# Opening projection rewritten as a flat work list with its first weight and x fetches issued ahead, and the weight split separated from its DMA

A Trainium2 kernel in Tile, reviewed for correctness before it was run.

## The reference

~~~python
import math
import jax, jax.numpy as jnp
from jax import lax
import numpy as np
D_MODEL = 2048
BATCH = 1
SEQ = 256
DEPTH = 1
N_BRANCH = 4
BR_WIDTH = 512
LRU_BLOCKS = 8
LRU_BLOCK = BR_WIDTH // LRU_BLOCKS
LRU_CONV = 4
LRU_C = 8.0
ATT_GROUPS = ((128, 1), (512, 4), (2048, 16))
ATT_HEADS_PER_GROUP = 4
ATT_HEAD_DIM = BR_WIDTH // ATT_HEADS_PER_GROUP
ATT_HEADS = len(ATT_GROUPS) * ATT_HEADS_PER_GROUP
ATT_QKV = ATT_HEADS * ATT_HEAD_DIM
ATT_SPAN = 128
N_BUCKETS = 32
MAX_DISTANCE = 2048
NEG_INF = -1e30
RWKV_HEAD = 64
RWKV_HEADS = BR_WIDTH // RWKV_HEAD
DECAY_RANK = 64
ICLR_RANK = 64
RWKV_GN_EPS = 64e-5
RWKV_SHIFT_W = 3 * BR_WIDTH + DECAY_RANK + ICLR_RANK
CONF_KERNEL = 31
LN_EPS = 1e-5
ALPHA = (2.0 * DEPTH) ** 0.25
BETA = (8.0 * DEPTH) ** -0.25
IN_SPLITS = (
    BR_WIDTH, BR_WIDTH,
    ATT_QKV, ATT_QKV, ATT_QKV, BR_WIDTH,
    BR_WIDTH, BR_WIDTH, BR_WIDTH, DECAY_RANK, ICLR_RANK, BR_WIDTH,
    BR_WIDTH, BR_WIDTH, BR_WIDTH,
    N_BRANCH * D_MODEL,
)
D_IN = sum(IN_SPLITS)
kernel_name = 'hybrid_rglru_dilattn_rwkv7_conformer_deepnorm'
def _layernorm(x, g, b, eps=LN_EPS):
    xf = x.astype(jnp.float32)
    mu = xf.mean(-1, keepdims=True)
    var = jnp.square(xf - mu).mean(-1, keepdims=True)
    return ((xf - mu) * lax.rsqrt(var + eps) * g + b).astype(x.dtype)
def _causal_depthwise_conv(x, w, b):
    width, ch = w.shape
    y = lax.conv_general_dilated(x, w[:, None, :], window_strides=(1,), padding=[(width - 1, 0)],
                                 dimension_numbers=('NWC', 'WIO', 'NWC'), feature_group_count=ch)
    return y + b
def _linear_scan(a, b):
    def op(c1, c2):
        a1, b1 = c1
        a2, b2 = c2
        return a1 * a2, a2 * b1 + b2
    _, h = lax.associative_scan(op, (a, b), axis=1)
    return h
def _rwkv7_scan(r, w, k, v, a, b):
    bsz, _, nh, n = r.shape
    def step(state, inp):
        r_t, w_t, k_t, v_t, a_t, b_t = inp
        sa = jnp.einsum('bhij,bhj->bhi', state, a_t)
        state = state * w_t[:, :, None, :] + sa[..., :, None] * b_t[:, :, None, :] + v_t[..., :, None] * k_t[:, :, None, :]
        return state, jnp.einsum('bhij,bhj->bhi', state, r_t)
    xs = tuple(jnp.moveaxis(t, 1, 0) for t in (r, w, k, v, a, b))
    s0 = jnp.zeros((bsz, nh, n, n), jnp.float32)
    _, ys = lax.scan(step, s0, xs)
    return jnp.moveaxis(ys, 0, 1)
def _t5_bucket(dist):
    max_exact = N_BUCKETS // 2
    large = max_exact + (np.log(np.maximum(dist, 1) / max_exact) / math.log(MAX_DISTANCE / max_exact)
                         * (N_BUCKETS - max_exact)).astype(np.int32)
    large = np.minimum(large, N_BUCKETS - 1)
    return np.where(dist < max_exact, dist, large).astype(np.int32)
def _group_bias(table, dilation):
    qi = np.arange(ATT_SPAN)[:, None]
    kj = np.arange(2 * ATT_SPAN)[None, :]
    dist = qi + ATT_SPAN - kj
    valid = (dist >= 0) & (dist <= ATT_SPAN)
    bucket = _t5_bucket(np.clip(dist, 0, ATT_SPAN) * dilation)
    bias = jnp.where(valid[..., None], table[bucket].astype(jnp.float32), NEG_INF)
    return jnp.transpose(bias, (0, 2, 1))
def _dilated_window_attention(q, k, v, bias, dilation):
    bsz, s, h, dh = q.shape
    m_rows = s // dilation
    nb = -(-m_rows // ATT_SPAN)
    mp = nb * ATT_SPAN
    def to_res(t):
        t = jnp.transpose(t.reshape(bsz, m_rows, dilation, h, dh), (0, 2, 1, 3, 4))
        t = jnp.pad(t, ((0, 0), (0, 0), (0, mp - m_rows), (0, 0), (0, 0)))
        return t.reshape(bsz, dilation, nb, ATT_SPAN, h, dh)
    def with_prev(t):
        prev = jnp.pad(t, ((0, 0), (0, 0), (1, 0), (0, 0), (0, 0), (0, 0)))[:, :, :-1]
        return jnp.concatenate([prev, t], axis=3)
    qb = to_res(q).astype(jnp.float32)
    kw = with_prev(to_res(k)).astype(jnp.float32)
    vw = with_prev(to_res(v)).astype(jnp.float32)
    logits = jnp.einsum('brnqhd,brnkhd->brnqhk', qb, kw) * (dh ** -0.5) + bias
    first = (np.arange(nb)[:, None] == 0) & (np.arange(2 * ATT_SPAN)[None, :] < ATT_SPAN)
    logits = jnp.where(first[:, None, None, :], NEG_INF, logits)
    m = logits.max(-1)
    p = jnp.exp(logits - m[..., None])
    den = p.sum(-1)
    o = jnp.einsum('brnqhk,brnkhd->brnqhd', p, vw) / den[..., None]
    def from_res(t):
        t = t.reshape((bsz, dilation, mp) + t.shape[4:])[:, :, :m_rows]
        t = jnp.moveaxis(t, 1, 2)
        return t.reshape((bsz, s) + t.shape[3:])
    return from_res(o), from_res(m), from_res(den)
def _hybrid_layer(x, rel_bias, w_in, b_in, lru_conv_w, lru_conv_b, lru_gate_a_w, lru_gate_a_b,
                  lru_gate_x_w, lru_gate_x_b, lru_lambda, rwkv_mu, rwkv_w0, rwkv_w_up, rwkv_a0, rwkv_a_up,
                  rwkv_k_k, rwkv_k_a, rwkv_r_k, rwkv_gn_g, rwkv_gn_b, conf_dw_w, conf_dw_b, conf_ln_g,
                  conf_ln_b, w_br, w_out, ln_g, ln_b):
    bsz, s, _ = x.shape
    dt = x.dtype
    f32 = jnp.float32
    split_points = np.cumsum(IN_SPLITS)[:-1].tolist()
    h = jnp.einsum('bsd,de->bse', x, w_in) + b_in
    (a_x, a_gate, q, k, v, b_gate, c_r, c_k, c_v, c_wd, c_ad, c_gate,
     d_val, d_glu, d_gate, merge_logits) = jnp.split(h, split_points, axis=-1)
    u = _causal_depthwise_conv(a_x, lru_conv_w, lru_conv_b)
    ub = u.reshape(bsz, s, LRU_BLOCKS, LRU_BLOCK)
    gate_r = jax.nn.sigmoid(jnp.einsum('bsgi,gij->bsgj', ub, lru_gate_a_w).reshape(bsz, s, BR_WIDTH) + lru_gate_a_b)
    gate_i = jax.nn.sigmoid(jnp.einsum('bsgi,gij->bsgj', ub, lru_gate_x_w).reshape(bsz, s, BR_WIDTH) + lru_gate_x_b)
    log_a = -LRU_C * gate_r.astype(f32) * jax.nn.softplus(-lru_lambda.astype(f32))
    a_t = jnp.exp(log_a)
    mult = jnp.sqrt(-jnp.expm1(2.0 * log_a))
    y_a = _linear_scan(a_t, mult * (gate_i * u).astype(f32)).astype(dt)
    qh = q.reshape(bsz, s, ATT_HEADS, ATT_HEAD_DIM)
    kh = k.reshape(bsz, s, ATT_HEADS, ATT_HEAD_DIM)
    vh = v.reshape(bsz, s, ATT_HEADS, ATT_HEAD_DIM)
    outs, maxes, dens = [], [], []
    for g, (window, dil) in enumerate(ATT_GROUPS):
        hs = slice(g * ATT_HEADS_PER_GROUP, (g + 1) * ATT_HEADS_PER_GROUP)
        bias = _group_bias(rel_bias[:, hs], dil)
        o_g, m_g, s_g = _dilated_window_attention(qh[:, :, hs], kh[:, :, hs], vh[:, :, hs], bias, dil)
        outs.append(o_g)
        maxes.append(m_g)
        dens.append(s_g)
    m_all = jnp.stack(maxes)
    wts = jnp.exp(m_all - m_all.max(0)) * jnp.stack(dens)
    y_b = (wts[..., None] * jnp.stack(outs)).sum(0) / wts.sum(0)[..., None]
    y_b = y_b.reshape(bsz, s, BR_WIDTH).astype(dt)
    c_in = jnp.concatenate([c_r, c_k, c_v, c_wd, c_ad], axis=-1)
    c_prev = jnp.pad(c_in, ((0, 0), (1, 0), (0, 0)))[:, :-1]
    c_in = c_in + rwkv_mu * (c_prev - c_in)
    r, kx, vv, wd, ad = jnp.split(c_in, [BR_WIDTH, 2 * BR_WIDTH, 3 * BR_WIDTH, 3 * BR_WIDTH + DECAY_RANK], axis=-1)
    w_log = -jax.nn.softplus(-(rwkv_w0 + jnp.tanh(wd) @ rwkv_w_up).astype(f32)) - 0.5
    decay = jnp.exp(-jnp.exp(w_log))
    a_icl = jax.nn.sigmoid((rwkv_a0 + ad @ rwkv_a_up).astype(f32))
    def heads(t):
        return t.reshape(bsz, s, RWKV_HEADS, RWKV_HEAD)
    kxf = kx.astype(f32)
    kk = heads(kxf * rwkv_k_k)
    kk = kk / jnp.maximum(jnp.sqrt(jnp.sum(kk * kk, -1, keepdims=True)), 1e-12)
    kc = heads(kxf * (1.0 + (a_icl - 1.0) * rwkv_k_a))
    rh = heads(r.astype(f32))
    vf = heads(vv.astype(f32))
    wy = _rwkv7_scan(rh, heads(decay), kc, vf, -kk, kk * heads(a_icl))
    mu = wy.mean(-1, keepdims=True)
    var = jnp.square(wy - mu).mean(-1, keepdims=True)
    wy = ((wy - mu) * lax.rsqrt(var + RWKV_GN_EPS)).reshape(bsz, s, BR_WIDTH) * rwkv_gn_g + rwkv_gn_b
    bonus = jnp.sum(rh * kc * rwkv_r_k, -1, keepdims=True) * vf
    y_c = (wy + bonus.reshape(bsz, s, BR_WIDTH)).astype(dt)
    cu = d_val * jax.nn.sigmoid(d_glu)
    cu = _causal_depthwise_conv(cu, conf_dw_w, conf_dw_b)
    y_d = jax.nn.silu(_layernorm(cu, conf_ln_g, conf_ln_b))
    merge_g = jax.nn.sigmoid(merge_logits).reshape(bsz, s, N_BRANCH, D_MODEL)
    ys = (y_a, y_b, y_c, y_d)
    gates = (a_gate, b_gate, c_gate, d_gate)
    mixed = jnp.zeros_like(x)
    for n in range(N_BRANCH):
        mixed = mixed + merge_g[:, :, n] * jnp.einsum('bsc,cd->bsd', ys[n] * jax.nn.silu(gates[n]), w_br[n])
    out = jnp.einsum('bsd,de->bse', mixed, w_out)
    return _layernorm(ALPHA * x + out, ln_g, ln_b)
def setup_inputs(seed: int = 0) -> dict:
    key = jax.random.key(seed)
    ks = jax.random.split(key, 32)
    f32 = jnp.float32
    def nrm(k, shape, scale):
        return jax.random.normal(k, shape, f32) * scale
    def unif(k, shape, lo, hi):
        return jax.random.uniform(k, shape, f32, lo, hi)
    a_target = unif(ks[10], (DEPTH, BR_WIDTH), 0.9, 0.999)
    s_lam = a_target ** (1.0 / LRU_C)
    return {
        'x': nrm(ks[0], (BATCH, SEQ, D_MODEL), 1.0),
        'att_rel_bias': nrm(ks[1], (N_BUCKETS, ATT_HEADS), 0.1),
        'w_in': nrm(ks[2], (DEPTH, D_MODEL, D_IN), D_MODEL ** -0.5),
        'b_in': nrm(ks[3], (DEPTH, D_IN), 0.02),
        'lru_conv_w': nrm(ks[4], (DEPTH, LRU_CONV, BR_WIDTH), LRU_CONV ** -0.5),
        'lru_conv_b': nrm(ks[5], (DEPTH, BR_WIDTH), 0.02),
        'lru_gate_a_w': nrm(ks[6], (DEPTH, LRU_BLOCKS, LRU_BLOCK, LRU_BLOCK), LRU_BLOCK ** -0.5),
        'lru_gate_a_b': nrm(ks[7], (DEPTH, BR_WIDTH), 0.02),
        'lru_gate_x_w': nrm(ks[8], (DEPTH, LRU_BLOCKS, LRU_BLOCK, LRU_BLOCK), LRU_BLOCK ** -0.5),
        'lru_gate_x_b': nrm(ks[9], (DEPTH, BR_WIDTH), 0.02),
        'lru_lambda': jnp.log(s_lam) - jnp.log1p(-s_lam),
        'rwkv_mu': unif(ks[11], (DEPTH, RWKV_SHIFT_W), 0.0, 1.0),
        'rwkv_w0': jnp.linspace(-6.5, -1.5, BR_WIDTH, dtype=f32)[None, :] + nrm(ks[12], (DEPTH, BR_WIDTH), 0.1),
        'rwkv_w_up': nrm(ks[13], (DEPTH, DECAY_RANK, BR_WIDTH), 0.5 * DECAY_RANK ** -0.5),
        'rwkv_a0': nrm(ks[14], (DEPTH, BR_WIDTH), 0.1),
        'rwkv_a_up': nrm(ks[15], (DEPTH, ICLR_RANK, BR_WIDTH), 0.5 * ICLR_RANK ** -0.5),
        'rwkv_k_k': 0.85 + nrm(ks[16], (DEPTH, BR_WIDTH), 0.02),
        'rwkv_k_a': 1.0 + nrm(ks[17], (DEPTH, BR_WIDTH), 0.02),
        'rwkv_r_k': nrm(ks[18], (DEPTH, RWKV_HEADS, RWKV_HEAD), 0.1),
        'rwkv_gn_g': 1.0 + nrm(ks[19], (DEPTH, BR_WIDTH), 0.02),
        'rwkv_gn_b': nrm(ks[20], (DEPTH, BR_WIDTH), 0.02),
        'conf_dw_w': nrm(ks[21], (DEPTH, CONF_KERNEL, BR_WIDTH), CONF_KERNEL ** -0.5),
        'conf_dw_b': nrm(ks[22], (DEPTH, BR_WIDTH), 0.02),
        'conf_ln_g': 1.0 + nrm(ks[23], (DEPTH, BR_WIDTH), 0.02),
        'conf_ln_b': nrm(ks[24], (DEPTH, BR_WIDTH), 0.02),
        'w_br': nrm(ks[25], (DEPTH, N_BRANCH, BR_WIDTH, D_MODEL), BR_WIDTH ** -0.5),
        'w_out': nrm(ks[26], (DEPTH, D_MODEL, D_MODEL), BETA * D_MODEL ** -0.5),
        'ln_g': 1.0 + nrm(ks[27], (DEPTH, D_MODEL), 0.02),
        'ln_b': nrm(ks[28], (DEPTH, D_MODEL), 0.02),
    }
def reference(x, att_rel_bias, w_in, b_in, lru_conv_w, lru_conv_b, lru_gate_a_w, lru_gate_a_b,
              lru_gate_x_w, lru_gate_x_b, lru_lambda, rwkv_mu, rwkv_w0, rwkv_w_up, rwkv_a0, rwkv_a_up,
              rwkv_k_k, rwkv_k_a, rwkv_r_k, rwkv_gn_g, rwkv_gn_b, conf_dw_w, conf_dw_b, conf_ln_g,
              conf_ln_b, w_br, w_out, ln_g, ln_b):
    for l in range(DEPTH):
        x = _hybrid_layer(x, att_rel_bias, w_in[l], b_in[l], lru_conv_w[l], lru_conv_b[l], lru_gate_a_w[l],
                          lru_gate_a_b[l], lru_gate_x_w[l], lru_gate_x_b[l], lru_lambda[l], rwkv_mu[l],
                          rwkv_w0[l], rwkv_w_up[l], rwkv_a0[l], rwkv_a_up[l], rwkv_k_k[l], rwkv_k_a[l],
                          rwkv_r_k[l], rwkv_gn_g[l], rwkv_gn_b[l], conf_dw_w[l], conf_dw_b[l], conf_ln_g[l],
                          conf_ln_b[l], w_br[l], w_out[l], ln_g[l], ln_b[l])
    return x
_first_inputs = setup_inputs
def setup_inputs(seed=0):
    import zlib
    import numpy as np
    out = dict(_first_inputs(seed))
    spreads = {}
    factors = {'att_rel_bias': 200.0,
     'b_in': 3.774,
     'lru_conv_b': 35.864,
     'lru_gate_a_b': 200.0,
     'lru_gate_x_b': 200.0,
     'rwkv_w_up': 8.0,
     'rwkv_a0': 8.0,
     'rwkv_k_k': 200.0,
     'rwkv_k_a': 88.811,
     'rwkv_gn_g': 149.785,
     'rwkv_gn_b': 144.715,
     'conf_dw_b': 8.0,
     'conf_ln_g': 200.0,
     'conf_ln_b': 200.0,
     'ln_g': 22.539,
     'ln_b': 21.833,
     'lru_gate_a_w': 30.312,
     'lru_lambda': 26.872,
     'lru_conv_w': 8.0,
     'lru_gate_x_w': 8.0}
    for name, (base, spread) in spreads.items():
        noise = np.random.default_rng([zlib.crc32(name.encode()), seed]).standard_normal(out[name].shape)
        drawn = base * np.exp(spread * noise) if base else spread * noise
        out[name] = __import__('jax').numpy.asarray(drawn.astype(out[name].dtype))
    for name, factor in factors.items():
        out[name] = (out[name] * factor).astype(out[name].dtype)
    return out
_narrow_inputs = setup_inputs
def setup_inputs(seed=0):
    out = dict(_narrow_inputs(seed))
    wider = {'att_rel_bias': 12.0,
     'rwkv_k_k': 8.55,
     'rwkv_k_a': 4.13,
     'rwkv_gn_g': 4.68,
     'rwkv_gn_b': 4.68,
     'conf_ln_g': 4.85,
     'conf_ln_b': 4.72,
     'ln_g': 3.17,
     'ln_b': 3.17}
    for name, times in wider.items():
        mean = out[name].mean()
        out[name] = (mean + times * (out[name] - mean)).astype(out[name].dtype)
    return out
_drawn_inputs = setup_inputs
def setup_inputs(seed=0):
    import zlib
    import numpy as np
    out = dict(_drawn_inputs(seed))
    spreads = {}
    factors = {}
    for name, (base, spread) in spreads.items():
        noise = np.random.default_rng([zlib.crc32(name.encode()), seed]).standard_normal(out[name].shape)
        drawn = base * np.exp(spread * noise) if base else spread * noise
        out[name] = __import__('jax').numpy.asarray(drawn.astype(out[name].dtype))
    for name, factor in factors.items():
        out[name] = (out[name] * factor).astype(out[name].dtype)
    return out
~~~

## The kernel before

This version passed the check below.

Parts that the change does not touch are left out, as marked.

~~~python
import math
from collections import deque
from contextlib import ExitStack
import numpy as np
import concourse.bass as bass
import concourse.tile as tile
from concourse import mybir
from concourse._compat import with_exitstack
F32 = mybir.dt.float32
F32R = mybir.dt.float32r
AF = mybir.ActivationFunctionType
ALU = mybir.AluOpType
AX = mybir.AxisListType
PSUM = bass.MemoryType.PSUM
DRAM = bass.MemoryType.DRAM
P = 128
T = 256
DM = 2048
KT = DM // P
KP = 2
BW = 512
NJ = BW // P
CH = 64
NCH = T // CH
ALPHA = 2.0 ** 0.25
DECAY = math.exp(-0.5)
NEG = -1e30
LRU_C = 8.0
AHEAD = 400
C_AX, C_AG, C_Q, C_K, C_V, C_BG = 0, 512, 1024, 2560, 4096, 5632
C_R, C_CK, C_CV, C_WA, C_CG = 6144, 6656, 7168, 7680, 7808
C_DV, C_DL, C_DG, C_M = 8320, 8832, 9344, 9856
PK_CONV, PK_CONVB, PK_GAB, PK_GXB, PK_LAM, PK_W0, PK_A0, PK_KK, PK_KA, PK_RK = 0, 4, 5, 6, 7, 8, 9, 10, 11, 12
PK_GNG, PK_GNB, PK_DWB, PK_CG, PK_CB, PK_DW = 13, 14, 15, 16, 17, 18
N_PK = 49
CS_ID, CS_MASK, CS_SCAN, CS_HS, CS_BLK, CS_ONE, CS_X0 = 0, 128, 256, 512, 544, 672, 800
N_CS = 1312
DISTANCES = ((127, 1, 129), (3, 4, 64), (15, 16, 16))
N_HOT = 209
ONE_PASS = (0, 512), (512, 512)
TWO_PASS = (1536, 512), (1024, 512)
class Paced:
    def __init__(self, tc, engine):
        self.tc, self.engine, self.side = tc, engine, False
    def __getattr__(self, name):
        f = getattr(self.engine, name)
        def call(*a, **k):
            ins = f(*a, **k)
            if self.side:
                self.tc.keep_in_program_order(ins)
            return ins
        return call
@with_exitstack
def tile_hybrid(
    ctx, tc, x, x_t, w_in, b_col, b_row, pk, mu, gate_a, gate_x, w_up, rel, w_br, w_out, ln_g, ln_b,
    cst, bsel, hot, out,
):
    nc = tc.nc
    S, G, PE = nc.scalar, nc.gpsimd, nc.tensor
    V = Paced(tc, nc.vector)
    cp = ctx.enter_context(tc.tile_pool(name="cp", bufs=1))
    ap = ctx.enter_context(tc.tile_pool(name="ap", bufs=1))
    rp = ctx.enter_context(tc.tile_pool(name="rp", bufs=1))
    wp = ctx.enter_context(tc.tile_pool(name="wp", bufs=1))
    xp = ctx.enter_context(tc.tile_pool(name="xp", bufs=1))
    bp = ctx.enter_context(tc.tile_pool(name="bp", bufs=1))
    pss = ctx.enter_context(tc.tile_pool(name="pss", bufs=4, space=PSUM))
    psb = ctx.enter_context(tc.tile_pool(name="psb", bufs=4, space=PSUM))
    dp = ctx.enter_context(tc.tile_pool(name="dp", bufs=1, space=DRAM))
    def big(tag, bufs, name, dt=F32):
        pool = ap if tag in ("mx4", "tt") else xp if tag in ("yh", "yl") else bp
        return pool.tile([P, NJ, T], dt, tag=tag, name=name, bufs=bufs)
    def tt(name, dt=F32):
        return big("tt", 5, name, dt)
    def rk(name, dt=F32):
        return big("rk", 12, name, dt)
    def ra(name, shape, dt=F32):
        return bp.tile(shape, dt, tag="ra", name=name, bufs=6)
    def bank(name):
        return psb.tile([P, 512], F32, tag="pb", name=name)
    zero = bp.tile([P, 512], mybir.dt.bfloat16, tag="mg", name="zero", bufs=2)
    V.memset(zero, 0.0)
    idle = psb.tile([P, 512], F32, tag="pb", name="idle")
    for _ in range(9):
        PE.matmul(idle, zero[:, 0:P], zero, start=True, stop=True)
    xh = xp.tile([P, KT, T], F32R, tag="xh", name="xh")
    xl = xp.tile([P, KT, T], F32R, tag="xl", name="xl")
    xr = x_t.rearrange("(k p) t -> p k t", p=P)
    def load(t, src):
        tc.keep_in_program_order(nc.sync.dma_start(t, src))
    def load_x(k, n):
        xs = rk("xs")[:, 0:n, :]
        load(xs, xr[:, k : k + n, :])
        return xs
    def split_x(xs, k, n):
        V.tensor_copy(xh[:, k : k + n, :], xs)
        V.tensor_tensor(xl[:, k : k + n, :], xs, xh[:, k : k + n, :].bitcast(F32), op=ALU.subtract)
    bc = cp.tile([P, 141], F32, name="bc")
    cs = cp.tile([P, CS_BLK], F32, name="cs")
    sums = cp.tile([P, CS_X0 - CS_BLK], F32R, name="sums")
    pkt = cp.tile([P, NJ, N_PK], F32, name="pkt")
    mut = cp.tile([P, 13], F32, name="mut")
    upt = cp.tile([P, BW], F32, name="upt")
    bd = []
    def load_parameters():
        for _ in range(9):
            yield pause()
        load(bc, b_col)
        load(mut, mu)
        yield pause()
        load(pkt, pk)
        yield pause()
        load(upt, w_up)
        yield pause()
        load(cs, cst[:, 0:CS_BLK])
        t = rk("sums_f").rearrange("p a b -> p (a b)")[:, 0 : CS_X0 - CS_BLK]
        load(t, cst[:, CS_BLK:CS_X0])
        V.tensor_copy(sums, t)
        yield pause()
        blocks = rk("blocks")
        V.memset(blocks, 0.0)
        bd.extend((blocks[:, :, 0:P], blocks[:, :, P:T]))
        for t, src in zip(bd, (gate_a, gate_x)):
            s4 = src.rearrange("(j e) i o -> i j e o", e=2)
            load(t[0:64, :, 0:64], s4[:, :, 0, :])
            load(t[64:128, :, 64:128], s4[:, :, 1, :])
            yield pause()
    ident = cs[:, CS_ID : CS_ID + P]
    mask = cs[:, CS_MASK : CS_MASK + P]
    blk = sums[:, 0:P]
    ones = sums[:, P : 2 * P]
    scanm = cs[:, CS_SCAN : CS_SCAN + T]
    hsel = cs[:, CS_HS : CS_HS + 32]
    eps_ln = cp.tile([P, 1], F32, name="eps_ln")
    V.memset(eps_ln, 1e-5)
    eps_gn = cp.tile([P, 1], F32, name="eps_gn")
    V.memset(eps_gn, 64e-5)
    def col(i, j):
        return pkt[:, j, i : i + 1]
    def bcol(c):
        return bc[:, c // P : c // P + 1]
    side = deque()
    credit = [0.0]
    def pump(budget):
        V.side = True
        credit[0] = min(credit[0], 0.0) + budget
        while side and credit[0] > 0:
            try:
                cost = next(side[0])
                credit[0] -= cost
            except StopIteration:
                side.popleft()
        V.side = False
    def pause():
        credit[0] = 0.0
        return 1.0
    def drain():
        pump(1e12)
    def split(src, c0, n, k, nk, queue=None):
        if nk == 1:
            raw = rk("raw1").rearrange("p a b -> p (a b)")[:, 0:n].rearrange("p (k n) -> p k n", k=1)
        else:
            raw = rp.tile([P, nk, n], F32, tag="raw", name="raw", bufs=4)
        (queue or nc.sync).dma_start(raw, src[:, k : k + nk, c0 : c0 + n])
        h = wp.tile([P, nk, n], F32R, tag="wh", name="wh", bufs=3)
        l = wp.tile([P, nk, n], F32R, tag="wl", name="wl", bufs=3)
        with tc.high_priority(offset=AHEAD):
            S.copy(h, raw)
            V.tensor_tensor(l, raw, h.bitcast(F32), op=ALU.subtract)
        return h, l
    def pieces(nk, n):
        kn = KP * 512 // n
        return [(k, kn) for k in range(0, nk, kn)]
    w_in_r = w_in.rearrange("(k p) c -> p k c", p=P)
    w_br_r = w_br.rearrange("(k p) c -> p k c", p=P)
    w_out_r = w_out.rearrange("(k p) c -> p k c", p=P)
    def columns(n):
        ps = [pss.tile([P, 2, T], F32, tag="ps", name="ps") for _ in range((n // P + 1) // 2)]
        return [ps[j // 2][:, j % 2, :] for j in range(n // P)]
    def multiply(ps, h, l, k0, kn, nk, rh, rl, j0=0):
        for j in range(j0, len(ps)):
            for k in range(kn):
                kk = k0 + k
                for i, (w, r) in enumerate(((h, rh), (h, rl), (l, rh))):
                    PE.matmul(
                        ps[j],
                        w[:, k, (j - j0) * P : (j - j0 + 1) * P],
                        r[:, kk, :],
                        start=(kk == 0 and i == 0 and j % 2 == 0),
                        stop=(kk == nk - 1 and i == 2),
                        skip_group_check=True,
                    )
    def channel_major(src, nk, c0, n, rh, rl, budget):
        ps = columns(n)
        for k0, kn in pieces(nk, n):
            multiply(ps, *split(src, c0, n, k0, kn), k0, kn, nk, rh, rl)
            pump(budget * n * kn / (512 * KP))
        return ps
    def opening(cols, budget):
        pss_ = [columns(512) for _ in cols]
        for k0, kn in ((0, 1), (1, 1)) + tuple((k, KP) for k in range(2, KT, KP)):
            xs = load_x(k0, kn)
            for n, (c0, ps) in enumerate(zip(cols, pss_)):
                early = S if k0 < 2 and n == 0 else None
                if k0 == 0 and n == 0:
                    parts_ = [split(w_in_r, c0 + q * T, T, 0, 1, early) for q in range(2)]
                    split_x(xs, k0, kn)
                    for q, (h, l) in enumerate(parts_):
                        multiply(ps[0 : 2 * q + 2], h, l, 0, 1, KT, xh, xl, 2 * q)
                    continue
                h, l = split(w_in_r, c0, 512, k0, kn, early)
                if n == 0:
                    split_x(xs, k0, kn)
                multiply(ps, h, l, k0, kn, KT, xh, xl)
                pump(budget * kn / KP)
        return pss_
    def by_token(h, l):
        return [lambda k, t, a=a: a[:, k, t * P : (t + 1) * P] for a in (h, l)]
    def row(src):
        return src.rearrange("(o n) -> o n", o=1).partition_broadcast(P)
    def token_major(src, nk, c0, lh, ll, budget, n=512):
        ps = [pss.tile([P, 512], F32, tag="ps", name="ps") for _ in range(2)]
        for k0, kn in pieces(nk, n):
            h, l = split(src, c0, n, k0, kn)
            for t in range(2):
                for k in range(kn):
                    kk = k0 + k
                    for i, (a, w) in enumerate(((lh, h), (ll, h), (lh, l))):
                        PE.matmul(
                            ps[t][:, 0:n],
                            a(kk, t),
                            w[:, k, :],
                            start=(kk == 0 and i == 0),
                            stop=(kk == nk - 1 and i == 2),
                        )
            pump(budget * n * kn / (512 * KP))
        return ps
    BUD = 1300.0
    def proj(c0, n=512):
        return channel_major(w_in_r, KT, c0, n, xh, xl, BUD)
    def silu_gate(c0, name):
        ps = proj(c0)
        g = tt(name)
        for j in range(NJ):
            b = bcol(c0 + j * P)
            S.activation(g[:, j, :], ps[j], AF.Sigmoid, bias=b)
            V.scalar_tensor_tensor(g[:, j, :], ps[j], b, g[:, j, :], op0=ALU.add, op1=ALU.mult)
        return g
    def gated(y, g, name):
        h = big("yh", 1, name + "h", F32R)
        l = big("yl", 1, name + "l", F32R)
        V.tensor_tensor(g, y, g, op=ALU.mult)
        S.copy(h, g)
        V.tensor_tensor(l, g, h.bitcast(F32), op=ALU.subtract)
        return h, l
    def softplus_neg(res):
        lam = pkt[:, :, PK_LAM]
        t = [cp.tile([P, NJ], F32, name=f"sp{i}") for i in range(6)]
        na, u, s, s2, q, sp = t
        res.append(sp)
        yield 0
        V.tensor_scalar(na, lam, -1.0, None, op0=ALU.mult)
        V.tensor_tensor(na, na, lam, op=ALU.min)
        S.activation(u, na, AF.Exp)
        V.tensor_scalar(s, u, 2.0, None, op0=ALU.add)
        V.reciprocal(s, s)
        V.tensor_tensor(s, s, u, op=ALU.mult)
        V.tensor_tensor(s2, s, s, op=ALU.mult)
        V.memset(q, 1.0 / 17)
        for n in (15, 13, 11, 9, 7, 5, 3, 1):
            V.tensor_tensor(q, q, s2, op=ALU.mult)
            V.tensor_scalar(q, q, 1.0 / n, None, op0=ALU.add)
        V.tensor_tensor(q, q, s, op=ALU.mult)
        V.tensor_scalar(sp, lam, -1.0, 0.0, op0=ALU.mult, op1=ALU.max)
        V.scalar_tensor_tensor(sp, q, 2.0, sp, op0=ALU.mult, op1=ALU.add)
        V.tensor_scalar(sp, sp, LRU_C, None, op0=ALU.mult)
        yield 2500
    def pad_tile(name):
        return ap.tile([P, NJ, 288], F32, tag="pad", name=name, bufs=1)
    def lru(ax, sps, res):
        (sp8,) = sps
        u = tt("u")
        for j in range(NJ):
            V.tensor_scalar(u[:, j, :], ax[:, j, :], col(PK_CONV + 3, j), col(PK_CONVB, j), op0=ALU.mult, op1=ALU.add)
            for back in range(1, 4):
                o = u[:, j, back:T]
                V.scalar_tensor_tensor(o, ax[:, j, 0 : T - back], col(PK_CONV + 3 - back, j), o, op0=ALU.mult, op1=ALU.add)
            yield 1300
        th = tt("th")
        gi = tt("gi")
        for j in range(NJ):
            ps = bank("psg")
            PE.matmul(ps[:, 0:T], bd[0][:, j, :], u[:, j, :], start=True, stop=True)
            PE.matmul(ps[:, T:], bd[1][:, j, :], u[:, j, :], start=False, stop=True, skip_group_check=True)
            S.activation(th[:, j, :], ps[:, 0:T], AF.Sigmoid, bias=col(PK_GAB, j))
            S.activation(gi[:, j, :], ps[:, T:], AF.Sigmoid, bias=col(PK_GXB, j))
            yield 0
        rd = tt("rd")
        rs = tt("rs")
        for j in range(NJ):
            V.tensor_scalar(th[:, j, :], th[:, j, :], sp8[:, j : j + 1], None, op0=ALU.mult)
        yield 800
        S.activation(rd, th, AF.Exp, scale=-1.0)
        S.activation(th, th, AF.Tanh, scale=0.5)
        V.tensor_scalar(rd, rd, 0.5, 0.5, op0=ALU.mult, op1=ALU.add)
        V.scalar_tensor_tensor(rs, th, 1.0, rd, op0=ALU.add, op1=ALU.mult)
        yield 1700
        V.scalar_tensor_tensor(rd, rs, 2.0, rd, op0=ALU.subtract, op1=ALU.mult)
        yield 1100
        V.tensor_scalar(rs, th, 1e-33, None, op0=ALU.max)
        S.activation(rs, rs, AF.Sqrt)
        V.tensor_tensor(u, gi, u, op=ALU.mult)
        yield 1700
        V.scalar_tensor_tensor(th, th, 1e17, rs, op0=ALU.mult, op1=ALU.min)
        yield 1100
        V.scalar_tensor_tensor(th, th, -2.0, rd, op0=ALU.mult, op1=ALU.mult)
        yield 1100
        V.tensor_tensor(u, u, th, op=ALU.mult)
        yield 1100
        V.tensor_scalar(rd, rd, -2.0, -1.0, op0=ALU.mult, op1=ALU.add)
        yield 600
        y = gi
        for j in range(NJ):
            V.tensor_tensor_scan(y[:, j, :], rd[:, j, :], u[:, j, :], 0.0, ALU.mult, ALU.add)
        yield 1400
        res.append(y)
    def parts(src, alloc):
        h, l = alloc("sh", F32R), alloc("sl", F32R)
        S.copy(h, src)
        V.tensor_tensor(l, src, h.bitcast(F32), op=ALU.subtract)
        return h, l
    def total(ps, hl):
        for j in range(NJ):
            for i, r in enumerate(hl):
                PE.matmul(ps[:, 0:T], ones, r[:, j, :], start=(j == 0 and i == 0), stop=(j == NJ - 1 and i == 1))
    def conformer(cu, res):
        acc = tt("acc")
        for w in range(31):
            for j in range(NJ):
                if w == 0:
                    V.tensor_scalar(acc[:, j, :], cu[:, j, 0:T], col(PK_DW, j), col(PK_DWB, j), op0=ALU.mult, op1=ALU.add)
                else:
                    V.scalar_tensor_tensor(
                        acc[:, j, :], cu[:, j, w : w + T], col(PK_DW + w, j), acc[:, j, :], op0=ALU.mult, op1=ALU.add
                    )
                yield 400
        ps = bank("psm")
        total(ps, parts(acc, tt))
        mean = bp.tile([P, T], F32, tag="s1", name="mean", bufs=4)
        S.activation(mean, ps[:, 0:T], AF.Copy, scale=1.0 / BW)
        V.tensor_tensor(acc, acc, mean[:, None, :].to_broadcast([P, NJ, T]), op=ALU.subtract)
        sq = tt("csq")
        S.activation(sq, acc, AF.Square)
        yield 1100
        ps = bank("psv")
        total(ps, parts(sq, tt))
        rstd = bp.tile([P, T], F32, tag="s1", name="rstd", bufs=4)
        S.activation(rstd, ps[:, 0:T], AF.Sqrt, bias=eps_ln, scale=1.0 / BW)
        V.reciprocal(rstd, rstd)
        V.tensor_tensor(acc, acc, rstd[:, None, :].to_broadcast([P, NJ, T]), op=ALU.mult)
        yield 1500
        for j in range(NJ):
            S.activation(sq[:, j, :], acc[:, j, :], AF.Sigmoid, bias=col(PK_CB, j), scale=col(PK_CG, j))
            V.tensor_scalar(acc[:, j, :], acc[:, j, :], col(PK_CG, j), col(PK_CB, j), op0=ALU.mult, op1=ALU.add)
        V.tensor_tensor(acc, acc, sq, op=ALU.mult)
        yield 1900
        res.append(acc)
    def group_sum(hl, name):
        ps = [bank(name) for _ in range(2)]
        for j in range(NJ):
            for i, r in enumerate(hl):
                PE.matmul(
                    ps[j // 2][:, (j % 2) * T : (j % 2) * T + T],
                    blk,
                    r[:, j, :],
                    start=(j % 2 == 0 and i == 0),
                    stop=(i == 1),
                    skip_group_check=True,
                )
        return [p.rearrange("p (j t) -> p j t", j=2) for p in ps]
    def head_rsqrt(src, name, floor=None, eps=None, scale=1.0):
        sel = rk("sel").rearrange("p a b -> p (a b)")
        G.dma_start(sel[0:8, 0:512], bsel)
        selr = rk("selr", F32R).rearrange("p a b -> p (a b)")
        V.tensor_copy(selr[0:8, 0:512], sel[0:8, 0:512])
        ps = bank(name)
        for j in range(NJ):
            PE.matmul(ps[0:8, 0:T], hsel[:, j * 8 : j * 8 + 8], src[:, j, :], start=(j == 0), stop=(j == NJ - 1))
        r8 = sel[0:8, 512 : 512 + T]
        if floor is None:
            S.activation(r8, ps[0:8, 0:T], AF.Sqrt, bias=eps[0:8], scale=scale)
        else:
            V.tensor_scalar(r8, ps[0:8, 0:T], floor, None, op0=ALU.max)
            S.activation(r8, r8, AF.Sqrt)
        V.reciprocal(r8, r8)
        yield 2400
        h8, l8 = selr[0:8, 512 : 512 + T], selr[0:8, 512 + T : 512 + 2 * T]
        V.tensor_copy(h8, r8)
        V.tensor_tensor(l8, r8, h8.bitcast(F32), op=ALU.subtract)
        yield 600
        out = [bank(name) for _ in range(2)]
        for j in range(NJ):
            for i, r in enumerate((h8, l8)):
                PE.matmul(
                    out[j // 2][:, (j % 2) * T : (j % 2) * T + T],
                    selr[0:8, j * P : (j + 1) * P],
                    r,
                    start=(j % 2 == 0 and i == 0),
                    stop=(i == 1),
                    skip_group_check=True,
                )
        yield [p.rearrange("p (j t) -> p j t", j=2) for p in out]
    def half(a, h):
        return a[64 * h : 64 * h + 64]
    def rwkv(craw, cwa, res):
        rkv = []
        for n in range(3):
# ... lines 418 to 425 left out
            yield 1300
            rkv.append(d)
        r, kx, vv = rkv
        wa = bp.tile([P, T], F32, tag="s1", name="wa", bufs=4)
# ... lines 430 to 450 left out
        for ps in head_rsqrt(sq, "psn", floor=1e-24):
            if not isinstance(ps, list):
                yield ps
        for i in range(2):
# ... lines 455 to 486 left out
        for c in range(NCH):
# ... lines 488 to 492 left out
            yield 0
            wt.append(w)
        bh, kh = a, kc
        V.tensor_tensor(bh, bh, lc, op=ALU.mult)
        yield 1100
        V.tensor_tensor(kh, kh, lc, op=ALU.mult)
        pc = bp.tile([P, NJ, NCH], F32, tag="pc", name="pc", bufs=1)
# ... lines 500 to 502 left out
        scr1 = dp.tile([NCH, NJ, 2, CH, CH], F32, name="scr1")
        ab = []
        for c in range(NCH):
# ... lines 506 to 524 left out
            yield 1900
            ab.append(t)
        al = rk("al").rearrange("p a b -> p (a b)").rearrange("p (s t) -> p s t", s=32)
        s1 = scr1.rearrange("c j e s t -> (c j e) s t")
# ... lines 529 to 549 left out
        scr2 = dp.tile([2, 2, NCH * NJ, 2, 16, 32], F32, name="scr2")
        scr3 = dp.tile([2, NCH * NJ, 2, 32, 16], F32, name="scr3")
# ... lines 552 to 590 left out
        for m in range(2):
# ... lines 592 to 595 left out
            m8 = bp.tile([P, 2 * NJ], F32, tag="m8", name="m8", bufs=2)
# ... lines 597 to 603 left out
            for c in range(2):
                src = half(vc, c)
                S.copy(sv[m][64:128, c, :, 0, :], src[:, :, 0:64])
                S.copy(sv[m][0:64, c, :, 1, :], src[:, :, 64:128])
            yield 0
        for h in range(2):
            V.memset(half(sv[0], h)[:, 0, :, h, :], 0.0)
        wy = rk("wy")
        for c in range(NCH):
            s = sv[c // 2][:, c % 2]
            bks = ra("bks", [P, NJ, 2, CH])
            for i, t in enumerate((bh, kh)):
                V.tensor_tensor(bks[:, :, i, :], t[:, :, c * CH : (c + 1) * CH], pcb[:, :, c, :], op=ALU.mult)
            pt_ = bank("pbk").rearrange("p (j n) -> p j n", j=NJ)
# ... lines 618 to 628 left out
            us = bp.tile([P, NJ, CH], F32, tag="s1", name="us", bufs=4)
# ... lines 630 to 637 left out
            if c < NCH - 1:
                sd = bp.tile([P, NJ, CH], F32, tag="s1", name="sd", bufs=4)
# ... lines 640 to 673 left out
        for ps in head_rsqrt(sq, "psvar", eps=eps_gn, scale=1.0 / 64):
            if not isinstance(ps, list):
                yield ps
        for i in range(2):
# ... lines 678 to 683 left out
        yield 1900
        res.append(yc)
    frow = [dp.tile([4, 384], F32, name=f"frow{g}") for g in range(3)]
    fscr = [dp.tile([P, 4, 384], F32, name=f"fscr{g}") for g in range(3)]
    def bias_rows():
        rl = cp.tile([32, 12], F32, name="rl")
# ... lines 690 to 694 left out
        k = 0
        for g, (first, step, n) in enumerate(DISTANCES):
            hm = ra("hm", [4, 384])
            V.memset(hm, NEG)
            ps = bank("psf")
            tc.keep_in_program_order(
                PE.matmul(ps[0:4, 0:n], rl[:, 4 * g : 4 * g + 4], ht[:, k : k + n], start=True, stop=True)
            )
# ... lines 703 to 707 left out
    def bias_tiles():
        hb = []
        for g in range(3):
            f0 = fscr[g][:, :, :]
            t = rk("hb")
            G.dma_start(t, bass.AP(f0.tensor, f0.offset + P - 1, [[4 * 384 - 1, P], [384, 4], [1, T]]))
            hb.append(t)
        return hb
    def attention(qt, kt, vt, hb, res):
        scale = P ** -0.5
        y = tt("yb")
        for h in range(4):
            p0 = ra("p0", [P, 3, T])
            p1 = ra("p1", [P, 3, P])
            for q in range(2):
# ... lines 723 to 731 left out
                mx = bp.tile([P, 1], F32, tag="mx", name="mx", bufs=4)
                V.tensor_reduce(mx, lg[:, :, 0:w], axis=AX.XY, op=ALU.max, negate=True)
                dn = bp.tile([P, 1], F32, tag="dn", name="dn", bufs=4)
# ... lines 735 to 754 left out
            yield 0
        res.append(y)
    mixed = [big("mx4", 4, f"mixed{c}").rearrange("p a b -> p (a b)").rearrange("p (t n) -> p t n", t=2) for c in range(4)]
    mhl = []
    def merge(n, yh, yl, first, last):
        for c in range(4):
            c0 = C_M + n * DM + c * 512
            bias = bp.tile([P, 512], F32, tag="bm", name="bm", bufs=2)
            load(bias, row(b_row[c0 : c0 + 512]))
            ps = token_major(w_in_r, KT, c0, *by_token(xh, xl), BUD)
            gs = []
            for t in range(2):
                g = bp.tile([P, 512], F32, tag="mg", name="mg", bufs=2)
                V.tensor_tensor(g, ps[t], bias, op=ALU.add)
                S.activation(g, g, AF.Sigmoid)
                gs.append(g)
            if last and c == 3:
                mhl.extend(xp.tile([P, KT, T], F32R, tag="x" + q, name="m" + q) for q in "hl")
                side.extend(channels(i) for i in range(3))
            pb = token_major(w_br_r[:, n * NJ : (n + 1) * NJ, :], NJ, c * 512, *by_token(yh, yl), BUD)
            for t in range(2):
                m = mixed[c][:, t, :]
                if first:
                    V.tensor_tensor(m, pb[t], gs[t], op=ALU.mult)
                else:
                    V.tensor_tensor(gs[t], pb[t], gs[t], op=ALU.mult)
                    V.tensor_tensor(m, m, gs[t], op=ALU.add)
        if last:
            side.append(channels(3))
    def channels(c):
        mh, ml = mhl
# ... lines 786 to 796 left out
    sps = []
    side.append(load_parameters())
    side.append(softplus_neg(sps))
    side.append(bias_rows())
    def biased(t, c0, ps):
        for j in range(NJ):
# ... lines 803 to 811 left out
    for j in range(NJ):
        S.activation(cu[:, j, 30 : 30 + T], pd[j], AF.Sigmoid, bias=bcol(C_DL + j * P))
    side.append(lru(ax, sps, ya))
    ps = proj(C_DV)
    for j in range(NJ):
        o = cu[:, j, 30 : 30 + T]
        V.scalar_tensor_tensor(o, ps[j], bcol(C_DV + j * P), o, op0=ALU.add, op1=ALU.mult)
    side.append(conformer(cu, yd))
    craw = [shifted(C_R, "cr")]
    cwa = bp.tile([P, T], F32, tag="s1", name="cwa", bufs=4)
    ps = proj(C_WA, 128)
    S.activation(cwa, ps[0], AF.Identity, bias=bcol(C_WA))
    craw += [shifted(C_CK, "ck"), shifted(C_CV, "cv")]
    side.append(rwkv(craw, cwa, yc))
    def finish(gen_res):
        while not gen_res:
            pump(1)
    ga = silu_gate(C_AG, "ga")
    finish(ya)
# ... lines 831 to 839 left out
    def head_tiles(c0, name):
        r = []
        for g in range(3):
            t = rk(name)
            ps = proj(c0 + g * 512)
            for j in range(NJ):
                S.activation(t[:, j, :], ps[j], AF.Identity, bias=bcol(c0 + g * 512 + j * P))
            r.append(t)
        return r
    qt = head_tiles(C_Q, "qt")
    kt = head_tiles(C_K, "kt")
    vt = []
    for g in range(3):
        bv = ra("bv", [P, 512])
        G.dma_start(bv, row(b_row[C_V + g * 512 : C_V + (g + 1) * 512]))
        ps = token_major(w_in_r, KT, C_V + g * 512, *by_token(xh, xl), BUD)
        t = rk("vt").rearrange("p a b -> p (a b)").rearrange("p (t n) -> p t n", t=2)
        for i in range(2):
            V.tensor_tensor(t[:, i, :], ps[i], bv, op=ALU.add)
        vt.append(t)
    hb = bias_tiles()
    side.append(attention(qt, kt, vt, hb, yb))
    gb = silu_gate(C_BG, "gb")
    merge(2, *yhc, False, False)
# ... lines 864 to 877 left out
    for i in range(2):
        r = rk("rows").rearrange("p a b -> p (a b)")[0:2, :]
        for q, src in enumerate((ln_g, ln_b)):
            G.dma_start(r[q : q + 1, :], src[i * 1024 : (i + 1) * 1024].rearrange("(o n) -> o n", o=1))
        rows.append(r)
    nb2 = [cp.tile([P, 2], F32, name=f"nb{t}") for t in range(2)]
    for t in range(2):
        V.memset(nb2[t], 1.0)
    st = [cp.tile([P, 5, 6], F32, name=f"st{t}") for t in range(2)]
# ... lines 887 to 894 left out
    def store(t, c0, n, i):
        (nc.sync if i % 2 else S).dma_start(out[t * P : (t + 1) * P, c0 : c0 + n], cut(z[t], c0, n))
    def scaled(t):
        for c0, n in ONE_PASS:
            V.tensor_tensor(cut(z[t], c0, n), cut(z[t], c0, n), cut(lng, c0, n), op=ALU.mult)
    rstds = []
    def norm(t):
        mv = cp.tile([P, 2], F32, name=f"mv{t}")
        V.bn_aggr(mv, st[t])
        nm = cp.tile([P, 1], F32, name=f"nm{t}")
        V.tensor_scalar(nm, mv[:, 0:1], -1.0, None, op0=ALU.mult)
        rstd = cp.tile([P, 1], F32, name=f"rstd{t}")
        rstds.append(rstd)
        S.activation(rstd, mv[:, 1:2], AF.Sqrt, bias=eps_ln)
        for i, (c0, n) in enumerate(TWO_PASS):
            zc = cut(z[t], c0, n)
            V.scalar_tensor_tensor(zc, zc, nm, cut(lng, c0, n), op0=ALU.add, op1=ALU.mult)
# ... lines 912 to 916 left out
    def shift(t):
        ps = bank("pn")
        PE.transpose(ps[0:2, 0:P], nb2[t], ident)
        lt = bp.tile([P, T], F32, tag="s1", name="lt", bufs=4)[0:2, 0:P]
        S.copy(lt, ps[0:2, 0:P])
        r = []
        for c0, n in ONE_PASS:
            ps = bank("pn")
            PE.matmul(ps[:, 0:n], lt, cut(rows, c0, n), start=True, stop=True)
            r.append(ps)
        return r
    def ended(t, ps):
        for i, (c0, n) in enumerate(ONE_PASS):
            zc = cut(z[t], c0, n)
            V.scalar_tensor_tensor(zc, zc, rstds[t], ps[i][:, 0:n], op0=ALU.mult, op1=ALU.add)
            store(t, c0, n, i + t)
    lasth = [rk("lasth", F32R) for _ in range(4)]
    lastl = [rk("lastl", F32R) for _ in range(4)]
    for i, (c0, n) in enumerate(((0, 512), (512, 512), (1024, 512), (1536, 256))):
        ps = token_major(w_out_r, KT, c0, mix(0), mix(1), BUD, n)
        for t in range(2):
            residual(t, i, c0, n, ps[t])
    for k in range(0, KT, 4):
        raw = rp.tile([P, 4, T], F32, tag="raw", name="raw", bufs=4)
        nc.sync.dma_start(raw, w_out_r[:, k : k + 4, DM - T :])
        S.copy(lasth[k // 4], raw)
        V.tensor_tensor(lastl[k // 4], raw, lasth[k // 4].bitcast(F32), op=ALU.subtract)
    V.side = True
    for t in range(2):
        scaled(t)
    for t in range(2):
        ps = pss.tile([P, 512], F32, tag="ps", name="ps")
        for k in range(KT):
            for i, (a, w) in enumerate(((0, lasth), (1, lasth), (0, lastl))):
                PE.matmul(ps[:, 0:T], mix(a)(k, t), w[k // 4][:, k % 4, :], start=(k == 0 and i == 0), stop=(k == KT - 1 and i == 2))
        residual(t, 4, DM - T, T, ps)
        norm(t)
# ... lines 954 to 956 left out
def _constants():
# ... lines 958 to 975 left out
    for first, step, n in DISTANCES:
        for i in range(n):
            d = 255 - (first + step * i)
            if d < 16:
                b = d
            else:
                b = min(31, 16 + int(np.int32(np.log(np.float64(d) / 16) / math.log(2048 / 16) * 16)))
            hot[b, k] = 1.0
            k += 1
    return cs, bsel, hot
_OUT = (1, 256, 2048)
def _arrays(i):
    f = {k: np.asarray(v)[0] if k != "att_rel_bias" else np.asarray(v) for k, v in i.items()}
    rows = [f["lru_conv_w"]]
    for k in (
        "lru_conv_b", "lru_gate_a_b", "lru_gate_x_b", "lru_lambda", "rwkv_w0", "rwkv_a0", "rwkv_k_k", "rwkv_k_a",
        "rwkv_r_k", "rwkv_gn_g", "rwkv_gn_b", "conf_dw_b", "conf_ln_g", "conf_ln_b",
    ):
        rows.append(f[k].reshape(1, BW))
    rows.append(f["conf_dw_w"])
    pk = np.concatenate(rows, 0).reshape(N_PK, NJ, P).transpose(2, 1, 0)
    cs, bsel, hot = _constants()
# ... lines 998 to 1018 left out
def kernel(**inputs):
# ... lines 1020 to 1023 left out
    for name, a in _arrays(inputs).items():
        arrays[f"in_{name}"] = a
        args.append(nc.dram_tensor(f"in_{name}", a.shape, mybir.dt.from_np(a.dtype), kind="ExternalInput").ap())
    out = nc.dram_tensor("out_0", (T, DM), F32, kind="ExternalOutput").ap()
# ... lines 1028 to 1032 left out
~~~

## The change

The opening of the kernel is limited by how soon the first x and weight pieces arrive. The change separates `fetch` (the DMA) from `split` (the high and low float32r parts), flattens the opening into a `todo` list, and issues the first five fetches before any compute. Their order on the two DMA-issuing engines is pinned with `keep_in_program_order`. The arithmetic is unchanged, and side work is pumped once per k piece, with the same total credit for k0 ≥ 1.

~~~diff
--- before.py
+++ after.py
@@ -155,14 +155,19 @@
         credit[0] = 0.0
         return 1.0
     def drain():
         pump(1e12)
-    def split(src, c0, n, k, nk, queue=None):
+    def fetch(src, c0, n, k, nk, queue=None):
         if nk == 1:
             raw = rk("raw1").rearrange("p a b -> p (a b)")[:, 0:n].rearrange("p (k n) -> p k n", k=1)
         else:
             raw = rp.tile([P, nk, n], F32, tag="raw", name="raw", bufs=4)
-        (queue or nc.sync).dma_start(raw, src[:, k : k + nk, c0 : c0 + n])
+        ins = (queue or nc.sync).dma_start(raw, src[:, k : k + nk, c0 : c0 + n])
+        if queue:
+            tc.keep_in_program_order(ins)
+        return raw
+    def split(src, c0, n, k, nk, raw=None):
+        raw = raw or fetch(src, c0, n, k, nk)
         h = wp.tile([P, nk, n], F32R, tag="wh", name="wh", bufs=3)
         l = wp.tile([P, nk, n], F32R, tag="wl", name="wl", bufs=3)
         with tc.high_priority(offset=AHEAD):
             S.copy(h, raw)
@@ -197,23 +202,25 @@
             pump(budget * n * kn / (512 * KP))
         return ps
     def opening(cols, budget):
         pss_ = [columns(512) for _ in cols]
+        todo = []
         for k0, kn in ((0, 1), (1, 1)) + tuple((k, KP) for k in range(2, KT, KP)):
-            xs = load_x(k0, kn)
-            for n, (c0, ps) in enumerate(zip(cols, pss_)):
-                early = S if k0 < 2 and n == 0 else None
-                if k0 == 0 and n == 0:
-                    parts_ = [split(w_in_r, c0 + q * T, T, 0, 1, early) for q in range(2)]
-                    split_x(xs, k0, kn)
-                    for q, (h, l) in enumerate(parts_):
-                        multiply(ps[0 : 2 * q + 2], h, l, 0, 1, KT, xh, xl, 2 * q)
-                    continue
-                h, l = split(w_in_r, c0, 512, k0, kn, early)
-                if n == 0:
-                    split_x(xs, k0, kn)
-                multiply(ps, h, l, k0, kn, KT, xh, xl)
-                pump(budget * kn / KP)
+            todo += [(k0, kn, n, q, T if k0 == 0 and n == 0 else 512) for n in range(2) for q in range(2 if k0 == 0 and n == 0 else 1)]
+        def get(k0, kn, n, q, w):
+            xs = load_x(k0, kn) if n == 0 and q == 0 else None
+            return xs, fetch(w_in_r, cols[n] + q * w, w, k0, kn, S if kn == 1 and n == 0 else nc.sync)
+        got = [get(*p) for p in todo[:5]]
+        for i, (k0, kn, n, q, w) in enumerate(todo):
+            if i >= len(got):
+                got.append(get(*todo[i]))
+            xs, raw = got[i]
+            h, l = split(w_in_r, 0, w, k0, kn, raw)
+            if xs is not None:
+                split_x(xs, k0, kn)
+            multiply(pss_[n][0 : 2 * q + w // P], h, l, k0, kn, KT, xh, xl, 2 * q)
+            if n:
+                pump(budget * kn)
         return pss_
     def by_token(h, l):
         return [lambda k, t, a=a: a[:, k, t * P : (t + 1) * P] for a in (h, l)]
     def row(src):
~~~

## The check

The check is the build for the chip, then a run in the instruction-level simulator with its race detector on. The run must end, and the outputs must be finite and agree with the reference within bounds. The ways it can end:

A. it passes
B. a data race: two accesses to the same memory (SBUF, PSUM or DRAM) that nothing orders, a PSUM bank conflict among them
C. a semaphore race: a wait that different increments can meet, or an increment or clear that is not ordered with a wait and can change what the wait sees
D. deadlock or hang: instructions wait on each other for ever, whether the build finds the cycle, the simulator stops, or the run times out
E. NaN or inf turns up in an output or on the way
F. wrong values: finite, but they differ from the reference by more than the check allows
G. a read of memory that was never written or still holds another tile's data, or an access out of bounds
H. the build refuses the kernel: no space, an operand or instruction that the hardware rules do not allow, or a check of the builder such as low-precision accumulation
I. the chip stops the program with an error

## The review, before the run

**Work list and indices.** `todo` holds three entries for k0=0 (two 256-wide halves of column set 0, then set 1 at 512). It has two entries for k0=1 and two for each of k0=2, 4, …, 14, so 19 in all. `multiply(pss_[n][0 : 2 * q + w // P], ..., 2 * q)` gives j=0,1 for q=0, j=2,3 for q=1 and j=0..3 for w=512, as before. The fetch column `cols[n] + q * w` is right. `got[i]` is filled for i<5 and appended one at a time afterwards. Safe.

**PSUM.** Two `columns(512)` calls take all four `pss` slots, as before. `start` falls on kk=0, i=0 and even j, once per bank, before the odd half of that bank. Safe.

**Slots.** The first five fetches hold two `xs` and five `raw1` tiles, 7 of the 12 `rk` slots, so none waits on a release. Later fetches are emitted at their own trip, after the work that frees `raw` (4), `wh` and `wl` (3 each). The pinned DMA order equals emission order, so no cycle is visible.

**x split.** `split_x(xs, k0, kn)` runs on the n=0, q=0 entry, before the first `multiply` that reads `xh` and `xl` for that k. Safe.

**Other callers of `split`.** They pass five positional arguments, so `raw` is None and `fetch` uses sync unpinned. `raw or fetch(...)` relies on a tile view being truthy, which is a small risk.

**Side work: the place that deserves the least trust.** `pump` advances `side`, whose head is `load_parameters()`. That generator begins with `for _ in range(9): yield pause()`, and only then runs `load(bc, b_col)`.

`pause` sets `credit[0] = 0.0` and returns 1.0, so after each such yield the credit is -1 and the `while` ends. Each `pump` call therefore advances the generator exactly one step, whatever its budget. What counts is the number of calls.

- Before: there was a call after every piece and column set except k0=0, n=0. That is 1 + 2 + 7·2 = 17 calls. Calls 1–9 used up the pauses, call 10 loaded `bc` and `mut`, and call 15 issued the last gate load.
- After: `if n: pump(budget * kn)` runs once per k piece, 2 + 7 = 9 calls. Call 9 stops at the ninth pause. Doubling the budget preserves the credit for k0 ≥ 1 but not the number of steps, so `bc` has not been loaded when `opening` returns.

The consumers follow at once. `S.activation(cu[:, j, 30 : 30 + T], pd[j], AF.Sigmoid, bias=bcol(C_DL + j * P))` reads `bc` through `bcol`, and `biased`, presumably applied to the C_AX columns, should do the same. The next visible `pump` is inside `proj(C_DV)`, which comes after them. Even a `drain()` in the omitted lines would advance only one step, because `pause` zeroes its credit, although that one step would load `bc`.

Tile derives dependencies from program order. With the read emitted before the only write of `bc`, no read-after-write edge exists. The later load becomes a write-after-read and is ordered after the consumers. `bc` is a `bufs=1` tile with no earlier write, so the bias operand is memory never written. Since a slot is given at the first write, the tile may not even have an address when it is read. If the read goes through, the simulator supplies NaN to `cu`, and to `ax` if `biased` reads `bc`.

The other parameters look safe. Call 10 onwards falls in the eight pumps of `proj(C_DV)`, and `pkt`, `cs`, `sums` and `bd` are used by generators queued behind `load_parameters`. `mut` and `upt` are needed only by later work.

**Numerics.** Products and accumulation are the same set as before. No change.

Chances: A 5, B 1, C 1, D 6, E 16, F 1, G 61, H 8, I 1.

Forecast: G

## The result

The version read memory that it had not written, or went out of bounds.

~~~text
RuntimeError: Attempt to read data for sbuf tensor bc_95 (id: 9) accessed memory that's uninitialized
~~~

## The repair

A later version passed the same check. Against the failing version:

~~~diff
--- before.py
+++ after.py
@@ -97,19 +97,19 @@
         V.tensor_tensor(xl[:, k : k + n, :], xs, xh[:, k : k + n, :].bitcast(F32), op=ALU.subtract)
     bc = cp.tile([P, 141], F32, name="bc")
     cs = cp.tile([P, CS_BLK], F32, name="cs")
     sums = cp.tile([P, CS_X0 - CS_BLK], F32R, name="sums")
     pkt = cp.tile([P, NJ, N_PK], F32, name="pkt")
     mut = cp.tile([P, 13], F32, name="mut")
     upt = cp.tile([P, BW], F32, name="upt")
     bd = []
     def load_parameters():
-        for _ in range(9):
+        for _ in range(4):
             yield pause()
         load(bc, b_col)
         load(mut, mu)
         yield pause()
         load(pkt, pk)
         yield pause()
         load(upt, w_up)
         yield pause()
         load(cs, cst[:, 0:CS_BLK])
~~~

## Why

**The fault.** `load_parameters` is a generator that does its work in steps, and the new `opening` resumes it fewer times. The lines involved are `for _ in range(9):` / `yield pause()` in the unchanged generator and `if n:` / `pump(budget * kn)` in the rewritten loop.

`pause()` executes `credit[0] = 0.0` and returns 1.0. `pump` then does `credit[0] -= cost`, the credit becomes -1, and `while side and credit[0] > 0` ends. A positive budget above 1 therefore buys exactly one step, however large it is.

**The count before.** With two column sets, `pump` ran after every piece except k0=0, n=0. That is 1 call at k0=0, 2 at k0=1 and 2 for each of the seven pieces k0=2, 4, …, 14, so 17 in all. Calls 1 to 9 used up the pauses. Call 10, at k0=8, n=0, ran `load(bc, b_col)` and `load(mut, mu)`. Call 15 issued the last gate load.

**The count after.** `pump` runs only for n=1, which is once per k piece: 2 + 7 = 9 calls. The ninth, at k0=14, stops at the ninth `yield pause()`. The load of `bc` needed a tenth. Passing `budget * kn` instead of `budget * kn / KP` keeps the total credit for k0 ≥ 1, but the size of the credit was not what limited this generator.

**From there to the message.** After `opening` the code reads `bc` through `bcol`. The visible reader is `S.activation(cu[:, j, 30 : 30 + T], pd[j], AF.Sigmoid, bias=bcol(C_DL + j * P))`, and it stands before `ps = proj(C_DV)`, the next visible place that pumps. Dependencies follow the order in which the code emits instructions, so a read emitted ahead of the only write gets no edge to that write. `bc` has one slot and no earlier writer. The simulator therefore refuses the read of `bc_95` as uninitialized.

**The repair.** `range(9)` becomes `range(4)`. Calls 1 to 4 are now pauses and call 5, at k0=6, n=1, emits the loads of `bc` and `mut`. Calls 6 to 9 emit `pkt`, `upt`, then `cs` with `sums`, then the first gate block. The second gate block comes with the tenth call, after `opening`.

The load now precedes every reader of `bc` in code order, so the readers wait for it. This cures the fault and does not merely silence the check. It still rests on a count: nothing in the code ties the number of pauses to the number of `pump` calls.

The repair diff has this one changed line. The `todo` list, the five early fetches, the pinned DMA order and `raw or fetch(...)` all remain in the version that passed, so none of them was at fault. By the same count `range(8)` would also place the load of `bc` inside `opening`, on the last call (not run).

**Not settled.** The message names the tensor and not the instruction. `biased` and the lines after it are partly left out, so the first failing read may be there or in the activation above. The budget passed to `opening` is not printed either; the counts assume that the share passed to each `pump` call exceeds 1.

## On a chip

By the code, the chip would do harm silently: the activation would take whatever bytes the slot of `bc` held as its bias, and the load would land only afterwards, giving wrong values in the branch that reads it unless those bytes happened to be the right ones. This rests on the order of the emitted instructions; no chip run is shown, and nothing shown measures what unwritten SBUF holds.

## The review in hindsight

The review named the fault and the letter. The deciding step was to read `pause` and `pump` together and conclude that "Each `pump` call therefore advances the generator exactly one step, whatever its budget. What counts is the number of calls." It then counted 17 calls against 9 and found `bc` one step short.

Two of its side possibilities did not occur. It allowed that the tile "may not even have an address when it is read", but the build went through and the simulator named the tensor. It also gave NaN a share, but the simulator stopped at the read itself. Its small doubt about `raw or fetch(...)` is closed by the repaired version, which keeps that line and passed.

## What to carry to other kernels

When side work is a generator resumed from a main loop, check what a resumption costs: if a step resets the credit, the number of calls decides the progress and a larger budget per call does not make up for fewer calls. After any restructuring of the loop, recount the calls and find the last point at which each parameter load is emitted, then compare it with the first reader in code order. Automatic dependency tracking orders a read only after writes already emitted, so a load that slips behind its reader leaves that reader with unwritten memory, or with older contents if the tile was written before; in this case nothing complained before the run.
